# A change to a kernel

A Trainium2 kernel in Tile for eight cores. Each change is traced through the code before it is run; then its result is given, and at the end why.

## The inputs

From the reference program:

~~~python
D_MODEL = 1024
BATCH = 1
SEQ = 256
DEPTH = 2
CHUNK = 64
Q_BLOCK = 128
ROPE_BASE = 10000.0
EPS = 1e-6
MLA_HEADS = 8
MLA_NOPE = 64
MLA_ROPE = 32
MLA_V = 64
MLA_Q_LORA = 256
MLA_KV_LORA = 128
FOX_HEADS = 8
FOX_DIM = 64
RET_HEADS = 4
RET_QK = 256
RET_V = 512
N_GROUPS = 4
EXPERTS_PER_GROUP = 8
N_EXPERTS = N_GROUPS * EXPERTS_PER_GROUP
TOP_K = 2
D_EXPERT = 512
MOE_BLOCK = 128
N_EVEN = (DEPTH + 1) // 2
N_ODD = DEPTH // 2
EVEN_IN = MLA_Q_LORA + MLA_KV_LORA + MLA_ROPE + 3 * FOX_HEADS * FOX_DIM + FOX_HEADS
EVEN_MIX = MLA_HEADS * MLA_V + FOX_HEADS * FOX_DIM
ODD_IN = 2 * RET_HEADS * RET_QK + 2 * RET_HEADS * RET_V
ODD_MIX = RET_HEADS * RET_V
kernel_name = 'hybrid_mla_fox_retention_hmoe'
_drawn_inputs = setup_float32
def setup_float32(seed: int = 0) -> dict:
    key = jax.random.key(0)
    ks = jax.random.split(key, 24)
    nrm = lambda k, shape, fan_in: jax.random.normal(k, shape, jnp.float32) * (fan_in ** -0.5)
    gain = lambda k, shape: 1.0 + 0.02 * jax.random.normal(k, shape, jnp.float32)
    return {
        'x': jax.random.normal(ks[0], (BATCH, SEQ, D_MODEL), jnp.float32),
        'ln_mix_e': gain(ks[1], (N_EVEN, D_MODEL)),
        'w_in_e': nrm(ks[2], (N_EVEN, D_MODEL, EVEN_IN), D_MODEL),
        'ln_q_e': gain(ks[3], (N_EVEN, MLA_Q_LORA)),
        'w_uq_e': nrm(ks[4], (N_EVEN, MLA_Q_LORA, MLA_HEADS * (MLA_NOPE + MLA_ROPE)), MLA_Q_LORA),
        'ln_kv_e': gain(ks[5], (N_EVEN, MLA_KV_LORA)),
        'w_ukv_e': nrm(ks[6], (N_EVEN, MLA_KV_LORA, MLA_HEADS * (MLA_NOPE + MLA_V)), MLA_KV_LORA),
        'b_f_e': 3.0 + 0.5 * jax.random.normal(ks[7], (N_EVEN, FOX_HEADS), jnp.float32),
        'w_out_e': nrm(ks[8], (N_EVEN, EVEN_MIX, D_MODEL), EVEN_MIX),
        'ln_mix_o': gain(ks[9], (N_ODD, D_MODEL)),
        'w_in_o': nrm(ks[10], (N_ODD, D_MODEL, ODD_IN), D_MODEL),
        'w_out_o': nrm(ks[11], (N_ODD, ODD_MIX, D_MODEL), ODD_MIX),
        'ln_ffn': gain(ks[12], (DEPTH, D_MODEL)),
        'w_rg': nrm(ks[13], (DEPTH, D_MODEL, N_GROUPS), D_MODEL),
        'b_rg': 0.01 * jax.random.normal(ks[14], (DEPTH, N_GROUPS), jnp.float32),
        'w_re': nrm(ks[15], (DEPTH, D_MODEL, N_EXPERTS), D_MODEL),
        'b_re': 0.01 * jax.random.normal(ks[16], (DEPTH, N_EXPERTS), jnp.float32),
        'w_gate': nrm(ks[17], (DEPTH, N_EXPERTS, D_MODEL, D_EXPERT), D_MODEL),
        'w_up': nrm(ks[18], (DEPTH, N_EXPERTS, D_MODEL, D_EXPERT), D_MODEL),
        'w_down': nrm(ks[19], (DEPTH, N_EXPERTS, D_EXPERT, D_MODEL), D_EXPERT),
        'ln_f': gain(ks[20], (D_MODEL,)),
    }
def setup_float32(seed=0):
    import zlib
    import numpy as np
    out = dict(_drawn_inputs(seed))
    spreads = {}
    factors = {'ln_q_e': 3.503, 'ln_f': 8.715, 'b_rg': 3.245, 'b_re': 3.544}
    for name, (base, spread) in spreads.items():
        noise = np.random.default_rng([zlib.crc32(name.encode()), seed]).standard_normal(out[name].shape)
        drawn = base * np.exp(spread * noise) if base else spread * noise
        out[name] = __import__('jax').numpy.asarray(drawn.astype(out[name].dtype))
    for name, factor in factors.items():
        out[name] = (out[name] * factor).astype(out[name].dtype)
    return out
def setup_inputs():
    return {k: jnp.asarray(v).astype(jnp.bfloat16) for k, v in setup_float32(0).items()}
~~~

## The kernel

This version passes the check below. Parts that the changes do not touch are left out, as marked.

~~~python
import numpy as np
import concourse.bass as bass
from concourse import mybir
BF = mybir.dt.bfloat16
F32 = mybir.dt.float32
I32 = mybir.dt.int32
ALU = mybir.AluOpType
ACT = mybir.ActivationFunctionType
AX = mybir.AxisListType
GROUPS = [list(range(8))]
EPS = 1e-6
NEG = -1e30
C = 32
LIMIT = C
DEPTH = 3
def input_shard_spec():
    e = (None, ("core_a", "core_b", "hbm"), None, None)
    return {"w_gate": e, "w_up": e, "w_down": e}
def _const_tables():
    p = np.arange(128)
    f = {}
    f["ident"] = np.eye(128)
# ... lines 23 to 30 left out
    co, si = np.tile(np.cos(ang), (2, 1)), np.tile(np.sin(ang), (2, 1))
# ... lines 32 to 45 left out
BF_NAMES = ["ident", "upper", "chunkmask", "causal", "stackI", "pair"]
def kernel(tc, ins, outs):
# ... lines 48 to 61 left out
    ):
        TAGS = {
            "xin": "m0", "wq1": "m0", "xg": "m1", "wk1": "m1", "xgl": "m2", "sqj": "m2", "wv1": "m2", "wc": "m3", "wg1": "m3",
            "hv": "m4", "ag1": "m5", "Ys": "m5", "XT": "m4", "wqkv": "m6", "wo1": "m6",
            "c32": "hallt", "hall": "hallt", "cn": "m4", "X2": "m4", "Ys2": "m5", "sg2": "f0", "P2": "f1", "Pw2": "f2", "hid2": "f3", "PwT2": "h3", "ml": "f0", "xf0": "f0", "xf1": "f1", "xf2": "f2", "xf3": "f3", "tCq": "f0", "qa": "f1", "tSq": "f1", "kc": "f2", "tCk": "f2", "sq2": "f3", "tSk": "f3", "fall": "m4",
            "roq": "g0", "k32": "g0", "q32": "g1", "rok": "g1", "z": "g2", "og": "g2", "za": "g3", "sqo": "g3",
            "cum": "g4", "v1": "g4", "onef": "g5", "ST": "g5", "fin": "g6", "hf32": "g6",
            "wout": "h0", "sgl": "h0", "P0": "h1", "P1": "h2", "PT0": "h3", "PT1": "h4",
        }
        def T(shape, dt, name):
            return sb.tile(shape, dt, name=name, tag=TAGS.get(name, name))
        def bank(dt=F32):
            return pp.tile([128, 512] if dt == F32 else [128, 1024], dt, name="bank", tag="bank")
        xin = T([128, 2, 1024], BF, "xin")
# ... lines 76 to 78 left out
        bfc = T([128, 5, 128], BF, "bfc")
        w_in = ins["w_in_e"][0].rearrange("(p k) n -> p k n", k=8)
        wc = T([128, 8, 416], BF, "wc")
        wqkv = T([128, 8, 3, 64], BF, "wqkv")
        wf8 = T([128, 8, 8], BF, "wf8")
        wuq = T([128, 2, 96], BF, "wuq")
        wukv = T([128, 128], BF, "wukv")
        bfb = T([66, 1], BF, "bfb")
        mlat = T([128, 3, 256], F32, "mlat")
        wout = T([128, 1024], BF, "wout")
        x_own = T([32, 1024], BF, "x_own")
# ... lines 90 to 103 left out
        ident = identt[:]
# ... lines 105 to 108 left out
        def after(d, name):
            tc.add_manual_dep(d.ins, name, mybir.DependencyInfo(mybir.DependencyClass.Sync, mybir.DependencyReason.DATA),
                              reason="order of the bulk loads")
        small = []
        def bulk(out, in_, gate=None):
            d = ld(out=out, in_=in_)
            if len(bulk_log) >= DEPTH:
                after(d, bulk_log[-DEPTH].ins.name)
            if gate is not None:
                after(d, gate.ins.name)
            bulk_log.append(d)
            for o, i in small[:3]:
                ld(out=o, in_=i)
            del small[:3]
        def load_in(t, src, gate=None):
            v = src.rearrange("(p k) n -> p k n", k=8)
            for j in range(2):
                bulk(t[:, 4 * j:4 * j + 4, :], v[:, 4 * j:4 * j + 4, :], gate)
        def load_g(l, e, gate=None):
            wg = wp.tile([128, 8, 512], BF, name="wg", tag="wg")
            load_in(wg, ins["w_gate"][l, e], gate)
            return wg
        def load_u(l, e, gate=None):
            wu = wp.tile([128, 8, 512], BF, name="wu", tag="wu")
            load_in(wu, ins["w_up"][l, e], gate)
            return wu
        def load_gu(l, e, gate=None):
            return load_g(l, e, gate), load_u(l, e, gate)
        def load_dn(l, e, gate=None):
            wd = wp.tile([128, 4, 1024], BF, name="wd", tag="wd")
            v = ins["w_down"][l, e].rearrange("(k p) n -> p k n", p=128)
            for j in range(2):
                bulk(wd[:, 2 * j:2 * j + 2, :], v[:, 2 * j:2 * j + 2, :], gate)
            return wd
# ... lines 143 to 165 left out
        def act(out, in_, func, **kw):
            d = nc.scalar.activation(out, in_, func, **kw)
            tc.add_manual_dep(d.ins, act_state["set"].name, order, reason="table set")
            act_state["last"] = d
            return d
        def act_set(i):
            ins_ = mybir.InstLoadActFuncSet(act_func_set_id=i, name=nc.get_next_instruction_name(),
                                            engine=mybir.EngineType.Activation)
            nc.scalar.add_instruction(ins_)
            if act_state["last"] is not None:
                tc.add_manual_dep(ins_, act_state["last"].ins.name, order, reason="table set")
            act_state["set"] = ins_
# ... lines 178 to 180 left out
        ones = T([128, 128], BF, "ones")
# ... lines 182 to 186 left out
        onef = T([66, 256], F32, "onef")
# ... lines 188 to 196 left out
        lnF = T([128, 43], F32, "lnF")
        wkp = T([128, 8, 64], BF, "wkp")
# ... lines 199 to 201 left out
        wf64 = T([128, 8, 64], BF, "wf64")
# ... lines 203 to 205 left out
        bfp = T([66, 1], F32, "bfp")
        nc.gpsimd.tensor_copy(bfp[0:2, :], bfb[0:2, :])
        wuq2 = T([128, 2, 2, 128], BF, "wuq2")
# ... lines 209 to 217 left out
        nc.gpsimd.tensor_copy(wr[:], wr_bf[:])
        def rsqrt(out, in_, scale=1.0):
            act(out, in_, ACT.Ln, bias=eps_t[0:out.shape[0], :], scale=scale)
            act(out, out, ACT.Exp, scale=-0.5)
        mm = nc.tensor.matmul
        pw = bank()
        for _ in range(24):
            mm(pw[:, 0:128], ones[:], ones[:], start=True, stop=True)
        xgh = T([128, 8, 256], BF, "xg")
        ms = T([128, 2], F32, "ms")
        rsc = T([128, 2], F32, "rsc")
        ec = T([128, 2], F32, "ec")
        sqj = T([128, 1024], BF, "sqj")
        xfs = []
        for tt in range(2):
            pt = bank(BF)
            for k in range(8):
                nc.tensor.transpose(pt[:, k * 128:(k + 1) * 128], xin[:, tt, :].rearrange("p (q k) -> p k q", k=8)[:, k, :], ident)
            for j in range(2):
                xf = T([128, 4, 128], F32, "xf%d" % (2 * tt + j))
                nc.vector.tensor_tensor(xf[:], pt[:, j * 512:(j + 1) * 512].rearrange("p (k t) -> p k t", k=4),
                                        lnT[:, 4 * j:4 * j + 4].unsqueeze(2).to_broadcast([128, 4, 128]), op=ALU.mult)
                nc.scalar.copy(xgh[:, 4 * j:4 * j + 4, tt * 128:(tt + 1) * 128], xf[:])
                xfs.append((tt, j, xf))
        for tt in range(2):
            nc.scalar.activation(sqj[:], xin[:, tt, :], ACT.Square, scale=1.0 / 32, accum_out=ms[:, tt:tt + 1])
        rsqrt(rsc[:], ms[:])
        xgl = T([128, 8, 256], BF, "xgl")
        for tt, j, xf in xfs:
            sl = (slice(None), slice(4 * j, 4 * j + 4), slice(tt * 128, (tt + 1) * 128))
            nc.vector.tensor_tensor(xgl[sl], xf[:], xgh[sl], op=ALU.subtract)
        nc.vector.tensor_scalar(ec[:], ms[:], EPS, EPS, op0=ALU.add, op1=ALU.mult)
        dgf = T([128, 2, 2, 128], F32, "dgf")
        for tt in range(2):
            nc.vector.tensor_scalar(dgf[:, 0, tt, :], identf[:], rsc[:, tt:tt + 1], None, op0=ALU.mult)
            nc.vector.tensor_scalar(dgf[:, 1, tt, :], identf[:], ec[:, tt:tt + 1], None, op0=ALU.mult)
        xhl = (xgh, xgl)
        pkv = bank()
        pqs = [bank(), bank()]
        pX = bank()
        pY = bank()
        def mm_X():
            for k in range(8):
                for j in range(2):
                    mm(pX[64 * j:64 * j + 64, 0:256], wqkv[:, k, j, :], xgh[:, k, :], start=k == 0, stop=k == 7, skip_group_check=True)
        def mm_Y(i):
            for k in range(8):
                for j, w in enumerate((wf64, wkp)):
                    mm(pY[64 * j:64 * j + 64, 0:256], w[:, k, :], xhl[i][:, k, :], start=i == 0 and k == 0, stop=i == 1 and k == 7,
                       skip_group_check=True)
        def mm_kv(i):
            for k in range(8):
                mm(pkv[:, 0:256], wc[:, k, 256:384], xhl[i][:, k, :], start=i == 0 and k == 0, stop=i == 1 and k == 7,
                   skip_group_check=True)
        def mm_q(i, m):
            for k in range(8):
                mm(pqs[m][:, 0:256], wc[:, k, m * 128:(m + 1) * 128], xhl[i][:, k, :], start=i == 0 and k == 0,
                   stop=i == 1 and k == 7, skip_group_check=True)
        prow = bank()
        pm2 = bank()
        mm_q(0, 0)
        mm_q(0, 1)
        mm_kv(0)
        for j in range(2):
            for tt in range(2):
                mm(prow[:, j * 256 + tt * 128:j * 256 + (tt + 1) * 128], onesf[:], dgf[:, j, tt, :], start=True, stop=True)
        rs = T([128, 512], F32, "rs")
        nc.vector.tensor_copy(rs[:], prow[:])
        rsb = rs[:, 0:256]
        epsx = rs[:, 256:512]
        mm_kv(1)
        mm_q(1, 0)
        mm_q(1, 1)
        sq2 = T([128, 3, 256], BF, "sq2")
        ones256 = T([128, 128], BF, "ones256")
        nc.gpsimd.memset(ones256[:], 1.0 / 256)
        ones128 = T([128, 128], BF, "ones128")
        nc.gpsimd.memset(ones128[:], 1.0 / 128)
        nc.gpsimd.tensor_copy(lnF[:, 40:43], lnT[:, 40:43])
        ml = T([128, 2, 256], F32, "ml")
        c32 = T([128, 3, 256], F32, "c32")
        cn = T([128, 2, 3, 256], BF, "cn")
        nc.scalar.activation(sq2[:, 2, :], pkv[:, 0:256], ACT.Square)
        for m in range(2):
            nc.scalar.activation(sq2[:, m, :], pqs[m][:, 0:256], ACT.Square)
        mm_Y(0)
        mm(pm2[:, 256:512], ones128[:], sq2[:, 2, :], start=True, stop=True, skip_group_check=True)
        for m in range(2):
            mm(pm2[:, 0:256], ones256[:], sq2[:, m, :], start=m == 0, stop=m == 1, skip_group_check=True)
        mm_Y(1)
        for mi in (1, 0):
            nc.vector.tensor_tensor(ml[:, mi, :], pm2[:, mi * 256:(mi + 1) * 256], epsx, op=ALU.add)
            act(ml[:, mi, :], ml[:, mi, :], ACT.Ln)
            act(ml[:, mi, :], ml[:, mi, :], ACT.Exp, scale=-0.5)
        for j, src, mi in ((2, pkv[:, 0:256], 1), (0, pqs[0][:, 0:256], 0), (1, pqs[1][:, 0:256], 0)):
            nc.vector.scalar_tensor_tensor(c32[:, j, :], src, lnF[:, 40 + j:41 + j], ml[:, mi, :], op0=ALU.mult, op1=ALU.mult)
            nc.scalar.copy(cn[:, 0, j, :], c32[:, j, :])
            nc.vector.tensor_tensor(cn[:, 1, j, :], c32[:, j, :], cn[:, 0, j, :], op=ALU.subtract)
        mm_X()
        pvf = prow
        for tt in range(2):
            for k in range(8):
                mm(pvf[:, tt * 64:(tt + 1) * 64], xgh[:, k, tt * 128:(tt + 1) * 128], wqkv[:, k, 2, :], start=k == 0, stop=k == 7,
                   skip_group_check=True)
        xres = T([128, 8, 32], F32, "xres")
        pxo = bank()
        for k in range(8):
            mm(pxo[:, k * 32:(k + 1) * 32], x_own[:].rearrange("p (q k) -> p k q", k=8)[:, k, :], ident[0:32, 0:32], start=True, stop=True)
# ... lines 326 to 329 left out
        crow = T([66, 256], BF, "crow")
        zz, zb, cu = z[0:2, :], za[0:2, :], cum[0:2, :]
        nc.vector.tensor_tensor(zz, pY[0:2, 0:256], rs[0:2, 0:256], op=ALU.mult)
        nc.vector.tensor_scalar(zz, zz, bfp[0:2, :], None, op0=ALU.add)
        nc.scalar.activation(zb, zz, ACT.Abs)
        act(zb, zb, ACT.Exp, scale=-1.0)
        act(zb, zb, ACT.Ln, bias=1.0)
        nc.vector.scalar_tensor_tensor(zz, zz, 0.0, zb, op0=ALU.min, op1=ALU.subtract)
        nc.vector.tensor_tensor_scan(cu, onef[0:2, :], zz, 0.0, op0=ALU.mult, op1=ALU.add)
        nc.vector.tensor_copy(cumt[0:2, :], cu)
        nc.vector.scalar_tensor_tensor(crow[0:2, :], cumt[0:2, :], nm[0:2, :], cu, op0=ALU.mult, op1=ALU.add)
        qfT = T([64, 256], BF, "qfT")
        kfT = T([64, 256], BF, "kfT")
        nc.vector.scalar_tensor_tensor(qfT[:], pX[0:64, 0:256], 0.125, rs[0:64, 0:256], op0=ALU.mult, op1=ALU.mult)
        nc.vector.tensor_tensor(kfT[:], pX[64:128, 0:256], rs[64:128, 0:256], op=ALU.mult)
        vf = T([128, 2, 64], BF, "vf")
        for tt in range(2):
            nc.vector.tensor_scalar(vf[:, tt, :], pvf[:, tt * 64:(tt + 1) * 64], rsc[:, tt:tt + 1], None, op0=ALU.mult)
        kT = T([128, 2, 256], BF, "kT")
        qT = T([128, 2, 256], BF, "qT")
        k32 = T([128, 256], F32, "k32")
        q32 = T([128, 256], F32, "q32")
        kc = T([128, 256], F32, "kc")
        nc.gpsimd.tensor_tensor(kc[64:128, :], mlat[64:128, 2, :], rs[64:128, 0:256], op=ALU.mult)
        nc.vector.tensor_tensor(k32[64:128, :], pY[64:128, 0:256], kc[64:128, :], op=ALU.mult)
        pk = bank()
        for i in range(2):
            mm(pk[0:64, 0:256], wukv[:, 0:64], cn[:, i, 2, :], start=i == 0, stop=i == 1)
        pva = pk
        for tt in range(2):
            mm(pva[:, 256 + tt * 64:256 + (tt + 1) * 64], cn[:, 0, 2, tt * 128:(tt + 1) * 128], wukv[:, 64:128], start=True, stop=True)
        pq2 = bank()
        for j in range(2):
            for m in range(2):
                for i in range(2):
                    mm(pq2[:, j * 256:(j + 1) * 256], wuq2[:, j, m, :], cn[:, i, m, :], start=m == 0 and i == 0, stop=m == 1 and i == 1)
        nc.scalar.copy(k32[0:64, :], pk[0:64, 0:256])
        va = T([128, 2, 64], BF, "va")
        nc.scalar.copy(va[:], pva[:, 256:384].rearrange("p (t d) -> p t d", t=2))
        nc.scalar.copy(kT[:, 0, :], k32[:])
        nc.gpsimd.tensor_tensor(kT[:, 1, :], k32[:], kT[:, 0, :], op=ALU.subtract)
        qa = T([128, 2, 256], F32, "qa")
        nc.vector.tensor_tensor(qa[:], pq2[:].rearrange("p (j t) -> p j t", j=2), mlat[:, 0:2, :], op=ALU.mult)
        nc.vector.tensor_tensor(q32[:], qa[:, 0, :], qa[:, 1, :], op=ALU.add)
        nc.scalar.copy(qT[:, 0, :], q32[:])
        nc.vector.tensor_tensor(qT[:, 1, :], q32[:], qT[:, 0, :], op=ALU.subtract)
        nc.vector.tensor_copy(xres[:].rearrange("p k t -> p (k t)"), pxo[:, 0:256])
# ... lines 377 to 382 left out
        for a, (qk, vv, mask) in enumerate(kinds):
# ... lines 384 to 392 left out
            P = T([128, 384], BF, "P%d" % a)
# ... lines 394 to 405 left out
        for a, (qk, vv, mask) in enumerate(kinds):
            P, dgs = soft[a]
            pT = bank()
            PT = T([128, 384], BF, "PT%d" % a)
# ... lines 410 to 426 left out
        def load_wino(name, off, gate):
            wino_l[name] = T([128, 8, 256], BF, name)
            bulk(wino_l[name][:], wino[:, :, off], gate)
            return wino_l[name]
        ysend = T([128, 2, 1026], BF, "ysend")
        yrecv = T([128, 2, 1026], BF, "yrecv")
        def evac_y(banks, add=False):
            for i, (tt, n, pb) in enumerate(banks):
                dst = ysend[:, tt, 0:1024].rearrange("p (k q) -> p k q", k=8)[:, :, 64 * n:64 * n + 64]
                src = pb[:].rearrange("p (q k) -> p k q", k=8)
                if add:
                    nc.vector.tensor_tensor(dst, src, dst, op=ALU.add)
                elif i % 2 == 0:
                    nc.vector.tensor_copy(dst, src)
                else:
                    nc.scalar.copy(dst, src)
        trig = []
        def exchange(w):
            with tc.collective(replica_groups=GROUPS, shared_outs=[yrecv[:]], sems=1) as cc:
                (r,) = cc.sems
                inc = cc.remote_dma_broadcast_einops(
                    yrecv[:, :, 0:w], ysend[:, :, 0:w], remote_sem=r, rearrange="R (S t) a f -> S (R t) a f")
                trig.append(cc.last_trigger)
                cc.wait_inc(r, inc, acquire=[yrecv[:]])
        def reduce_y(fold):
            pr = bank()
            for k in range(8):
                for a in range(2):
                    mm(pr[:, k * 32 + 16 * a:k * 32 + 16 * a + 16], yrecv[:, a, k * 128:(k + 1) * 128], fold[a],
                       start=True, stop=True, skip_group_check=True)
            return pr
        def warm(n, lhsT, rhs):
            pj = bank()
            for _ in range(n):
                mm(pj[0:lhsT.shape[-1], 0:rhs.shape[-1]], lhsT, rhs, start=True, stop=True)
        def allgather(buf, src, **pat):
            with tc.collective(replica_groups=GROUPS, shared_outs=[buf[:]], sems=1) as cc:
                (r,) = cc.sems
                inc = cc.remote_dma_broadcast_einops(buf[:], src, remote_sem=r, **pat)
                trig.append(cc.last_trigger)
                cc.wait_inc(r, inc, acquire=[buf[:]])
        nsq = T([128, 8, 32], BF, "nsq")
# ... lines 469 to 472 left out
        def add_residual(fold=plain_fold):
            pr = reduce_y(fold)
            nc.vector.tensor_tensor(xres[:], pr[:, 0:256].rearrange("p (k t) -> p k t", k=8), xres[:], op=ALU.add)
        def norm_own(g0, out):
            nc.scalar.activation(nsq[:], xres[:], ACT.Square)
            nc.vector.tensor_tensor(xgn[:], xres[:], lnT[:, g0:g0 + 8].unsqueeze(2).to_broadcast([128, 8, 32]), op=ALU.mult)
            pn = bank()
            for k in range(8):
                mm(pn[:, 0:32], ones1k[:], nsq[:, k, :], start=k == 0, stop=k == 7)
            rsqrt(rsn[:], pn[:, 0:32])
            nc.vector.tensor_tensor(out, xgn[:], rsn[:].unsqueeze(1).to_broadcast([128, 8, 32]), op=ALU.mult)
        xgb = T([128, 8, 32], BF, "xgb")
        hsend = T([32, 1056], BF, "hsend")
        hall = T([128, 2, 1056], BF, "hall")
        brb = T([32, 2, 36], F32, "brb")
        pbr = bank()
        mm(pbr[0:32, 0:72], ones[0:1, 0:32], br[:].rearrange("p l n -> p (l n)"), start=True, stop=True)
        nc.vector.tensor_copy(brb[:].rearrange("p l n -> p (l n)"), pbr[0:32, 0:72])
        def moe(l, gu, dn, after_ag):
# ... lines 492 to 503 left out
            for k in range(8):
                nc.tensor.transpose(ph[0:32, k * 128:(k + 1) * 128], xgb[:, k, :], ident)
            L = T([32, 36], F32, "L")
            s8 = T([32, 8], F32, "s8")
# ... lines 508 to 525 left out
            nc.scalar.activation(hsend[:, 512:1024], ph[0:32, 512:1024], ACT.Copy, scale=rq)
            act(ee[:], emf, ACT.Exp, bias=s8[:, 2:3])
            nc.vector.scalar_tensor_tensor(ee[:], emf, m8[:, 1:2], ee[:], op0=ALU.is_ge, op1=ALU.mult, accum_out=s8[:, 3:4])
            nc.vector.reciprocal(s8[:, 5:6], s8[:, 3:4])
# ... lines 530 to 548 left out
            def moe_round(rd):
                P = T([128, 8, C], BF, "Pm")
# ... lines 551 to 557 left out
                XT = T([128, 8, 128], BF, "XT")
# ... lines 559 to 597 left out
                for mh in range(2):
                    for n in range(2):
                        for m in (2 * mh, 2 * mh + 1):
                            for e in range(4):
                                mm(pyb[n][32 * e:32 * e + 32, :], hid[:, e, m, :], dn[e][:, m, n * 512:(n + 1) * 512],
                                   start=m == 0, stop=m == 3, skip_group_check=True)
                for n in range(2):
                    nc.vector.tensor_copy(Ys[:, n * 512:n * 512 + 256], pyb[n][:, 0:256])
                    nc.scalar.copy(Ys[:, n * 512 + 256:n * 512 + 512], pyb[n][:, 256:512])
# ... lines 607 to 665 left out
        yb = []
        for tt in range(2):
# ... lines 668 to 677 left out
        def rest1():
            t1 = trig[-1]
            dn0.append(load_dn(0, 3, t1))
            load_wino("wq1", bass.ds(head * 256, 256), t1)
            load_wino("wk1", bass.ds(head * 256 + 1024, 256), t1)
            load_wino("wv1", bass.ds(pid * 256 + 2048, 256), t1)
            load_wino("wg1", bass.ds(pid * 256 + 4096, 256), t1)
            bulk(wo1[:], ins["w_out_o"][0][bass.ds(pid * 256, 256), :].rearrange("(k p) n -> p k n", p=128), t1)
            bulk(rett[:], ret_blob[:, :, :], t1)
            bulk(decay[:], dec_blob[bass.ds(head, 1), :, :].rearrange("a p n -> p (a n)"), t1)
        wo1 = T([128, 2, 1024], BF, "wo1")
        rett = T([128, 2, 256], F32, "rett")
        cosr, sinr = rett[:, 0, :], rett[:, 1, :]
        decay = T([128, 384], F32, "decay")
        moe(0, gu0, dn0, rest1)
        wq1, wk1, wv1, wg1 = (wino_l[n] for n in ("wq1", "wk1", "wv1", "wg1"))
        wg10 = load_g(1, 0, trig[-1])
        add_residual()
# ... lines 696 to 700 left out
        gu1 = [(wg10, load_u(1, 0, trig[-1]))] + [load_gu(1, e, trig[-1]) for e in range(1, 3)]
        warm(6, h1[:, 7, :], wq1[:, 0:2, :].rearrange("p k n -> p (k n)"))
        hv = T([128, 8, 256], BF, "hv")
        agv = ag1[:].rearrange("p r (k a t) -> p k a r t", k=8, a=2)
# ... lines 705 to 708 left out
        for nm_, w in (("q", wq1), ("k", wk1)):
# ... lines 710 to 720 left out
            nc.gpsimd.tensor_tensor(ro[:, 1, :], tS[:, 0, :], tC[:, 1, :], op=ALU.add)
            rot.append(ro)
        v1 = T([128, 2, 256], BF, "v1")
        for tt in range(2):
            pv_ = bank()
            for k in range(8):
                mm(pv_[:, 0:256], hv[:, k, tt * 128:(tt + 1) * 128], wv1[:, k, :], start=k == 0, stop=k == 7)
            nc.scalar.copy(v1[:, tt, :], pv_[:, 0:256])
# ... lines 729 to 732 left out
        sgl = T([128, 2, 256], F32, "sgl")
        act(sgl[:], psg[:].rearrange("p (m t) -> p m t", m=2), ACT.Silu)
        act_set(6)
        ro_q, ro_k = rot
        pS = bank()
        for m in range(2):
            mm(pS[:, 0:256], ro_k[:, m, 0:128], ro_q[:, m, :], start=m == 0, stop=m == 1)
        for m in range(2):
            mm(pS[:, 256:384], ro_k[:, m, 128:256], ro_q[:, m, 128:256], start=m == 0, stop=m == 1)
        ST = T([128, 384], BF, "ST")
        nc.vector.tensor_tensor(ST[:], pS[:, 0:384], decay[:], op=ALU.mult)
        po1 = bank()
        for mv in range(2):
            dst = po1[:, mv * 256:(mv + 1) * 256]
            mm(dst, v1[:, 0, mv * 128:(mv + 1) * 128], ST[:, 0:256], start=True, stop=False, skip_group_check=True)
            mm(dst[:, 128:256], v1[:, 1, mv * 128:(mv + 1) * 128], ST[:, 256:384], start=False, stop=True, skip_group_check=True)
        po1v = po1[:].rearrange("p (m t) -> p m t", m=2)
        sqo = T([128, 2, 256], BF, "sqo")
        nc.scalar.activation(sqo[:], po1v, ACT.Square)
        og = T([128, 2, 256], BF, "og")
        nc.vector.tensor_tensor(og[:], po1v, sgl[:], op=ALU.mult)
        pno = bank()
        for tt in range(2):
# ... lines 756 to 758 left out
        nc.vector.tensor_copy(ysend[:, :, 1024:1025], pnv)
        nc.vector.tensor_tensor(ysend[:, :, 1025:1026], pnv, ysend[:, :, 1024:1025], op=ALU.subtract)
        yb = []
        for tt in range(2):
            for n in range(2):
                pb = bank()
                for m in range(2):
                    mm(pb[:], og[:, m, tt * 128:(tt + 1) * 128], wo1[:, m, n * 512:(n + 1) * 512], start=m == 0, stop=m == 1)
                yb.append((tt, n, pb))
        evac_y(yb)
        exchange(1026)
        gu1.append(load_gu(1, 3, trig[-1]))
        warm(5, ysend[:, 1, 896:1024], ysend[:, 1, 0:512])
        dn1 = []
        pss = bank()
# ... lines 774 to 781 left out
        def rest3():
            for e in range(4):
                dn1.append(load_dn(1, e, trig[-1]))
        moe(1, gu1, dn1, rest3)
        add_residual()
        fin = T([128, 8, 32], BF, "fin")
        norm_own(32, fin[:])
        fb = T([32, 1024], BF, "fb")
# ... lines 790 to 799 left out
        fall = T([128, 2, 1024], BF, "fall")
# ... lines 801 to 804 left out
~~~

## The check

Each version is built for the chip and then run in the instruction-level simulator with its race detector on. The run must end, and the outputs must be finite and agree with the reference within bounds. A version can fail by a data race, a semaphore race, a deadlock, NaN or inf, wrong values, a read of memory that it has not written, or a refusal by the build. The simulator fills memory that was never written with NaN and refuses most reads of bytes that still belong to an earlier tile. Tile gives a tile its slot at its first write; tiles of one tag take their slots in the order in which the code first writes them, while other ready work may be reordered; a deadlock over slots is found when the kernel is built.

## Change 1, to the kernel above

~~~diff
--- before.py
+++ after.py
@@ -61,9 +61,10 @@
         tc.psum_pool(name="pp", bufs=8) as pp,
     ):
         TAGS = {
-            "xin": "m0", "wq1": "m0", "xg": "m1", "wk1": "m1", "xgl": "m2", "sqj": "m2", "wv1": "m2", "wc": "m3", "wg1": "m3",
+            "xin": "m0", "wq1": "m0", "xg": "m1", "wk1": "m1", "xgl": "m2", "sqj": "m4", "wv1": "m2", "wc": "m3", "wg1": "m3",
             "hv": "m4", "ag1": "m5", "Ys": "m5", "XT": "m4", "wqkv": "m6", "wo1": "m6",
-            "c32": "hallt", "hall": "hallt", "cn": "m4", "X2": "m4", "Ys2": "m5", "sg2": "f0", "P2": "f1", "Pw2": "f2", "hid2": "f3", "PwT2": "h3", "ml": "f0", "xf0": "f0", "xf1": "f1", "xf2": "f2", "xf3": "f3", "tCq": "f0", "qa": "f1", "tSq": "f1", "kc": "f2", "tCk": "f2", "sq2": "f3", "tSk": "f3", "fall": "m4",
+            "c32": "hallt", "hall": "hallt", "cn": "m4", "X2": "m4", "Ys2": "m5", "sg2": "f0", "P2": "f1", "Pw2": "f2", "hid2": "f3", "PwT2": "h3", "mlat": "rettm", "rett": "rettm", "rs": "rsd", "decay": "rsd", "x_own": "xofb", "fb": "xofb", "dgf": "hsd", "hsend": "hsd",
+            "sg00": "wf64", "sg01": "wkp", "sg10": "wuq2", "ml": "f0", "xf0": "f0", "xf1": "f1", "xf2": "f2", "xf3": "f3", "tCq": "f0", "qa": "f1", "tSq": "f1", "kc": "f2", "tCk": "f2", "sq2": "f3", "tSk": "f3", "fall": "m4",
             "roq": "g0", "k32": "g0", "q32": "g1", "rok": "g1", "z": "g2", "og": "g2", "za": "g3", "sqo": "g3",
             "cum": "g4", "v1": "g4", "onef": "g5", "ST": "g5", "fin": "g6", "hf32": "g6",
             "wout": "h0", "sgl": "h0", "P0": "h1", "P1": "h2", "PT0": "h3", "PT1": "h4",
@@ -125,7 +126,7 @@
             for j in range(2):
                 bulk(t[:, 4 * j:4 * j + 4, :], v[:, 4 * j:4 * j + 4, :], gate)
         def load_g(l, e, gate=None):
-            wg = wp.tile([128, 8, 512], BF, name="wg", tag="wg")
+            wg = wp.tile([128, 8, 512], BF, name="wg", tag="wg", bufs=5)
             load_in(wg, ins["w_gate"][l, e], gate)
             return wg
         def load_u(l, e, gate=None):
@@ -221,31 +222,34 @@
             act(out, out, ACT.Exp, scale=-0.5)
         mm = nc.tensor.matmul
         pw = bank()
-        for _ in range(24):
+        for _ in range(22):
             mm(pw[:, 0:128], ones[:], ones[:], start=True, stop=True)
         xgh = T([128, 8, 256], BF, "xg")
+        xgl = T([128, 8, 256], BF, "xgl")
         ms = T([128, 2], F32, "ms")
         rsc = T([128, 2], F32, "rsc")
         ec = T([128, 2], F32, "ec")
         sqj = T([128, 1024], BF, "sqj")
         xfs = []
-        for tt in range(2):
-            pt = bank(BF)
-            for k in range(8):
-                nc.tensor.transpose(pt[:, k * 128:(k + 1) * 128], xin[:, tt, :].rearrange("p (q k) -> p k q", k=8)[:, k, :], ident)
-            for j in range(2):
+        for j in range(2):
+            for tt in range(2):
+                pt = bank(BF)
+                for k in range(4):
+                    nc.tensor.transpose(pt[:, k * 128:(k + 1) * 128],
+                                        xin[:, tt, :].rearrange("p (q k) -> p k q", k=8)[:, 4 * j + k, :], ident)
                 xf = T([128, 4, 128], F32, "xf%d" % (2 * tt + j))
-                nc.vector.tensor_tensor(xf[:], pt[:, j * 512:(j + 1) * 512].rearrange("p (k t) -> p k t", k=4),
+                sl = (slice(None), slice(4 * j, 4 * j + 4), slice(tt * 128, (tt + 1) * 128))
+                nc.vector.tensor_tensor(xf[:], pt[:, 0:512].rearrange("p (k t) -> p k t", k=4),
                                         lnT[:, 4 * j:4 * j + 4].unsqueeze(2).to_broadcast([128, 4, 128]), op=ALU.mult)
-                nc.scalar.copy(xgh[:, 4 * j:4 * j + 4, tt * 128:(tt + 1) * 128], xf[:])
-                xfs.append((tt, j, xf))
+                nc.scalar.copy(xgh[sl], xf[:])
+                xfs.append((sl, xf))
+        for _ in range(12):
+            mm(pw[:, 0:128], ones[:], ones[:], start=True, stop=True)
+        for sl, xf in xfs:
+            nc.vector.tensor_tensor(xgl[sl], xf[:], xgh[sl], op=ALU.subtract)
         for tt in range(2):
             nc.scalar.activation(sqj[:], xin[:, tt, :], ACT.Square, scale=1.0 / 32, accum_out=ms[:, tt:tt + 1])
         rsqrt(rsc[:], ms[:])
-        xgl = T([128, 8, 256], BF, "xgl")
-        for tt, j, xf in xfs:
-            sl = (slice(None), slice(4 * j, 4 * j + 4), slice(tt * 128, (tt + 1) * 128))
-            nc.vector.tensor_tensor(xgl[sl], xf[:], xgh[sl], op=ALU.subtract)
         nc.vector.tensor_scalar(ec[:], ms[:], EPS, EPS, op0=ALU.add, op1=ALU.mult)
         dgf = T([128, 2, 2, 128], F32, "dgf")
         for tt in range(2):
@@ -254,40 +258,19 @@
         xhl = (xgh, xgl)
         pkv = bank()
         pqs = [bank(), bank()]
-        pX = bank()
-        pY = bank()
-        def mm_X():
-            for k in range(8):
-                for j in range(2):
-                    mm(pX[64 * j:64 * j + 64, 0:256], wqkv[:, k, j, :], xgh[:, k, :], start=k == 0, stop=k == 7, skip_group_check=True)
-        def mm_Y(i):
-            for k in range(8):
-                for j, w in enumerate((wf64, wkp)):
-                    mm(pY[64 * j:64 * j + 64, 0:256], w[:, k, :], xhl[i][:, k, :], start=i == 0 and k == 0, stop=i == 1 and k == 7,
-                       skip_group_check=True)
-        def mm_kv(i):
-            for k in range(8):
-                mm(pkv[:, 0:256], wc[:, k, 256:384], xhl[i][:, k, :], start=i == 0 and k == 0, stop=i == 1 and k == 7,
-                   skip_group_check=True)
-        def mm_q(i, m):
-            for k in range(8):
-                mm(pqs[m][:, 0:256], wc[:, k, m * 128:(m + 1) * 128], xhl[i][:, k, :], start=i == 0 and k == 0,
-                   stop=i == 1 and k == 7, skip_group_check=True)
+        lat = [(pqs[0], slice(0, 128)), (pqs[1], slice(128, 256)), (pkv, slice(256, 384))]
+        for i in range(2):
+            for h in range(2):
+                for pz, c in lat:
+                    for k in range(4 * h, 4 * h + 4):
+                        mm(pz[:, 0:256], wc[:, k, c], xhl[i][:, k, :], start=i == 0 and k == 0, stop=i == 1 and k == 7)
         prow = bank()
-        pm2 = bank()
-        mm_q(0, 0)
-        mm_q(0, 1)
-        mm_kv(0)
         for j in range(2):
             for tt in range(2):
                 mm(prow[:, j * 256 + tt * 128:j * 256 + (tt + 1) * 128], onesf[:], dgf[:, j, tt, :], start=True, stop=True)
         rs = T([128, 512], F32, "rs")
         nc.vector.tensor_copy(rs[:], prow[:])
-        rsb = rs[:, 0:256]
         epsx = rs[:, 256:512]
-        mm_kv(1)
-        mm_q(1, 0)
-        mm_q(1, 1)
         sq2 = T([128, 3, 256], BF, "sq2")
         ones256 = T([128, 128], BF, "ones256")
         nc.gpsimd.memset(ones256[:], 1.0 / 256)
@@ -297,32 +280,27 @@
         ml = T([128, 2, 256], F32, "ml")
         c32 = T([128, 3, 256], F32, "c32")
         cn = T([128, 2, 3, 256], BF, "cn")
-        nc.scalar.activation(sq2[:, 2, :], pkv[:, 0:256], ACT.Square)
+        kc = T([128, 256], F32, "kc")
+        nc.gpsimd.tensor_tensor(kc[64:128, :], mlat[64:128, 2, :], rs[64:128, 0:256], op=ALU.mult)
         for m in range(2):
             nc.scalar.activation(sq2[:, m, :], pqs[m][:, 0:256], ACT.Square)
+        nc.scalar.activation(sq2[:, 2, :], pkv[:, 0:256], ACT.Square)
+        pY = bank()
+        def mm_Y(i):
+            for k in range(8):
+                for j, w in enumerate((wf64, wkp)):
+                    mm(pY[64 * j:64 * j + 64, 0:256], w[:, k, :], xhl[i][:, k, :], start=i == 0 and k == 0, stop=i == 1 and k == 7,
+                       skip_group_check=True)
         mm_Y(0)
-        mm(pm2[:, 256:512], ones128[:], sq2[:, 2, :], start=True, stop=True, skip_group_check=True)
+        pm2 = bank()
         for m in range(2):
             mm(pm2[:, 0:256], ones256[:], sq2[:, m, :], start=m == 0, stop=m == 1, skip_group_check=True)
+        mm(pm2[:, 256:512], ones128[:], sq2[:, 2, :], start=True, stop=True, skip_group_check=True)
         mm_Y(1)
-        for mi in (1, 0):
-            nc.vector.tensor_tensor(ml[:, mi, :], pm2[:, mi * 256:(mi + 1) * 256], epsx, op=ALU.add)
-            act(ml[:, mi, :], ml[:, mi, :], ACT.Ln)
-            act(ml[:, mi, :], ml[:, mi, :], ACT.Exp, scale=-0.5)
-        for j, src, mi in ((2, pkv[:, 0:256], 1), (0, pqs[0][:, 0:256], 0), (1, pqs[1][:, 0:256], 0)):
-            nc.vector.scalar_tensor_tensor(c32[:, j, :], src, lnF[:, 40 + j:41 + j], ml[:, mi, :], op0=ALU.mult, op1=ALU.mult)
-            nc.scalar.copy(cn[:, 0, j, :], c32[:, j, :])
-            nc.vector.tensor_tensor(cn[:, 1, j, :], c32[:, j, :], cn[:, 0, j, :], op=ALU.subtract)
-        mm_X()
-        pvf = prow
-        for tt in range(2):
-            for k in range(8):
-                mm(pvf[:, tt * 64:(tt + 1) * 64], xgh[:, k, tt * 128:(tt + 1) * 128], wqkv[:, k, 2, :], start=k == 0, stop=k == 7,
-                   skip_group_check=True)
-        xres = T([128, 8, 32], F32, "xres")
-        pxo = bank()
-        for k in range(8):
-            mm(pxo[:, k * 32:(k + 1) * 32], x_own[:].rearrange("p (q k) -> p k q", k=8)[:, k, :], ident[0:32, 0:32], start=True, stop=True)
+        nc.vector.tensor_tensor(ml[:], pm2[:].rearrange("p (m t) -> p m t", m=2),
+                                epsx.unsqueeze(1).to_broadcast([128, 2, 256]), op=ALU.add)
+        act(ml[:], ml[:], ACT.Ln)
+        act(ml[:], ml[:], ACT.Exp, scale=-0.5)
         z = T([66, 256], F32, "z")
         za = T([66, 256], F32, "za")
         cum = T([66, 256], F32, "cum")
@@ -330,50 +308,66 @@
         crow = T([66, 256], BF, "crow")
         zz, zb, cu = z[0:2, :], za[0:2, :], cum[0:2, :]
         nc.vector.tensor_tensor(zz, pY[0:2, 0:256], rs[0:2, 0:256], op=ALU.mult)
-        nc.vector.tensor_scalar(zz, zz, bfp[0:2, :], None, op0=ALU.add)
-        nc.scalar.activation(zb, zz, ACT.Abs)
+        nc.scalar.activation(zb, zz, ACT.Abs, bias=bfp[0:2, :])
         act(zb, zb, ACT.Exp, scale=-1.0)
         act(zb, zb, ACT.Ln, bias=1.0)
-        nc.vector.scalar_tensor_tensor(zz, zz, 0.0, zb, op0=ALU.min, op1=ALU.subtract)
-        nc.vector.tensor_tensor_scan(cu, onef[0:2, :], zz, 0.0, op0=ALU.mult, op1=ALU.add)
+        for n, (j, src, mi) in enumerate(((2, pkv, 1), (0, pqs[0], 0), (1, pqs[1], 0))):
+            nc.vector.scalar_tensor_tensor(c32[:, j, :], src[:, 0:256], lnF[:, 40 + j:41 + j], ml[:, mi, :], op0=ALU.mult, op1=ALU.mult)
+            nc.scalar.copy(cn[:, 0, j, :], c32[:, j, :])
+            if n == 0:
+                nc.vector.tensor_scalar(zz, zz, bfp[0:2, :], 0.0, op0=ALU.add, op1=ALU.min)
+            (nc.gpsimd if n < 2 else nc.vector).tensor_tensor(cn[:, 1, j, :], c32[:, j, :], cn[:, 0, j, :], op=ALU.subtract)
+            if n == 1:
+                nc.vector.tensor_tensor(zz, zz, zb, op=ALU.subtract)
+                nc.vector.tensor_tensor_scan(cu, onef[0:2, :], zz, 0.0, op0=ALU.mult, op1=ALU.add)
         nc.vector.tensor_copy(cumt[0:2, :], cu)
         nc.vector.scalar_tensor_tensor(crow[0:2, :], cumt[0:2, :], nm[0:2, :], cu, op0=ALU.mult, op1=ALU.add)
+        pX = bank()
+        for k in range(8):
+            for j in range(2):
+                mm(pX[64 * j:64 * j + 64, 0:256], wqkv[:, k, j, :], xgh[:, k, :], start=k == 0, stop=k == 7, skip_group_check=True)
+        pvf = prow
+        for tt in range(2):
+            for k in range(8):
+                mm(pvf[:, tt * 64:(tt + 1) * 64], xgh[:, k, tt * 128:(tt + 1) * 128], wqkv[:, k, 2, :], start=k == 0, stop=k == 7,
+                   skip_group_check=True)
+        pk = bank()
+        for i in range(2):
+            mm(pk[0:64, 0:256], wukv[:, 0:64], cn[:, i, 2, :], start=i == 0, stop=i == 1)
+        for tt in range(2):
+            mm(pk[:, 256 + tt * 64:256 + (tt + 1) * 64], cn[:, 0, 2, tt * 128:(tt + 1) * 128], wukv[:, 64:128], start=True, stop=True)
+        xres = T([128, 8, 32], F32, "xres")
+        pxo = bank()
+        for k in range(8):
+            mm(pxo[:, k * 32:(k + 1) * 32], x_own[:].rearrange("p (q k) -> p k q", k=8)[:, k, :], ident[0:32, 0:32], start=True, stop=True)
+        pq2 = bank()
+        for j in range(2):
+            for n, (m, i) in enumerate(((0, 0), (0, 1), (1, 0), (1, 1))):
+                mm(pq2[:, j * 256:(j + 1) * 256], wuq2[:, j, m, :], cn[:, i, m, :], start=n == 0, stop=n == 3)
         qfT = T([64, 256], BF, "qfT")
         kfT = T([64, 256], BF, "kfT")
         nc.vector.scalar_tensor_tensor(qfT[:], pX[0:64, 0:256], 0.125, rs[0:64, 0:256], op0=ALU.mult, op1=ALU.mult)
         nc.vector.tensor_tensor(kfT[:], pX[64:128, 0:256], rs[64:128, 0:256], op=ALU.mult)
         vf = T([128, 2, 64], BF, "vf")
         for tt in range(2):
-            nc.vector.tensor_scalar(vf[:, tt, :], pvf[:, tt * 64:(tt + 1) * 64], rsc[:, tt:tt + 1], None, op0=ALU.mult)
+            nc.scalar.activation(vf[:, tt, :], pvf[:, tt * 64:(tt + 1) * 64], ACT.Copy, scale=rsc[:, tt:tt + 1])
         kT = T([128, 2, 256], BF, "kT")
         qT = T([128, 2, 256], BF, "qT")
         k32 = T([128, 256], F32, "k32")
         q32 = T([128, 256], F32, "q32")
-        kc = T([128, 256], F32, "kc")
-        nc.gpsimd.tensor_tensor(kc[64:128, :], mlat[64:128, 2, :], rs[64:128, 0:256], op=ALU.mult)
         nc.vector.tensor_tensor(k32[64:128, :], pY[64:128, 0:256], kc[64:128, :], op=ALU.mult)
-        pk = bank()
-        for i in range(2):
-            mm(pk[0:64, 0:256], wukv[:, 0:64], cn[:, i, 2, :], start=i == 0, stop=i == 1)
-        pva = pk
-        for tt in range(2):
-            mm(pva[:, 256 + tt * 64:256 + (tt + 1) * 64], cn[:, 0, 2, tt * 128:(tt + 1) * 128], wukv[:, 64:128], start=True, stop=True)
-        pq2 = bank()
-        for j in range(2):
-            for m in range(2):
-                for i in range(2):
-                    mm(pq2[:, j * 256:(j + 1) * 256], wuq2[:, j, m, :], cn[:, i, m, :], start=m == 0 and i == 0, stop=m == 1 and i == 1)
-        nc.scalar.copy(k32[0:64, :], pk[0:64, 0:256])
-        va = T([128, 2, 64], BF, "va")
-        nc.scalar.copy(va[:], pva[:, 256:384].rearrange("p (t d) -> p t d", t=2))
-        nc.scalar.copy(kT[:, 0, :], k32[:])
-        nc.gpsimd.tensor_tensor(kT[:, 1, :], k32[:], kT[:, 0, :], op=ALU.subtract)
+        nc.gpsimd.tensor_copy(kT[64:128, 0, :], k32[64:128, :])
+        nc.gpsimd.tensor_tensor(kT[64:128, 1, :], k32[64:128, :], kT[64:128, 0, :], op=ALU.subtract)
         qa = T([128, 2, 256], F32, "qa")
         nc.vector.tensor_tensor(qa[:], pq2[:].rearrange("p (j t) -> p j t", j=2), mlat[:, 0:2, :], op=ALU.mult)
+        nc.scalar.copy(kT[0:64, 0, :], pk[0:64, 0:256])
         nc.vector.tensor_tensor(q32[:], qa[:, 0, :], qa[:, 1, :], op=ALU.add)
         nc.scalar.copy(qT[:, 0, :], q32[:])
+        nc.vector.tensor_tensor(kT[0:64, 1, :], pk[0:64, 0:256], kT[0:64, 0, :], op=ALU.subtract)
         nc.vector.tensor_tensor(qT[:, 1, :], q32[:], qT[:, 0, :], op=ALU.subtract)
-        nc.vector.tensor_copy(xres[:].rearrange("p k t -> p (k t)"), pxo[:, 0:256])
+        va = T([128, 2, 64], BF, "va")
+        nc.scalar.copy(va[:], pk[:, 256:384].rearrange("p (t d) -> p t d", t=2))
+        nc.scalar.copy(xres[:].rearrange("p k t -> p (k t)"), pxo[:, 0:256])
         po = bank()
         mixT = T([128, 256], BF, "mixT")
         offq = (0, 128)
@@ -442,11 +436,12 @@
                     nc.scalar.copy(dst, src)
         trig = []
         def exchange(w):
-            with tc.collective(replica_groups=GROUPS, shared_outs=[yrecv[:]], sems=1) as cc:
-                (r,) = cc.sems
+            with tc.collective(replica_groups=GROUPS, shared_outs=[yrecv[:]], sems=2) as cc:
+                r, snt = cc.sems
                 inc = cc.remote_dma_broadcast_einops(
-                    yrecv[:, :, 0:w], ysend[:, :, 0:w], remote_sem=r, rearrange="R (S t) a f -> S (R t) a f")
+                    yrecv[:, :, 0:w], ysend[:, :, 0:w], remote_sem=r, local_sem=snt, rearrange="R (S t) a f -> S (R t) a f")
                 trig.append(cc.last_trigger)
+                cc.wait_inc(snt, nc.gpsimd.remote_dma_broadcast_local_sem_inc, acquire_for_writing=[ysend[:]], block_collective=True)
                 cc.wait_inc(r, inc, acquire=[yrecv[:]])
         def reduce_y(fold):
             pr = bank()
@@ -460,10 +455,11 @@
             for _ in range(n):
                 mm(pj[0:lhsT.shape[-1], 0:rhs.shape[-1]], lhsT, rhs, start=True, stop=True)
         def allgather(buf, src, **pat):
-            with tc.collective(replica_groups=GROUPS, shared_outs=[buf[:]], sems=1) as cc:
-                (r,) = cc.sems
-                inc = cc.remote_dma_broadcast_einops(buf[:], src, remote_sem=r, **pat)
+            with tc.collective(replica_groups=GROUPS, shared_outs=[buf[:]], sems=2) as cc:
+                r, snt = cc.sems
+                inc = cc.remote_dma_broadcast_einops(buf[:], src, remote_sem=r, local_sem=snt, **pat)
                 trig.append(cc.last_trigger)
+                cc.wait_inc(snt, nc.gpsimd.remote_dma_broadcast_local_sem_inc, acquire_for_writing=[src], block_collective=True)
                 cc.wait_inc(r, inc, acquire=[buf[:]])
         nsq = T([128, 8, 32], BF, "nsq")
         xgn = T([128, 8, 32], F32, "xgn")
@@ -484,6 +480,7 @@
         xgb = T([128, 8, 32], BF, "xgb")
         hsend = T([32, 1056], BF, "hsend")
         hall = T([128, 2, 1056], BF, "hall")
+        hsend_w = bfc[:].rearrange("p n c -> p (n c)")[:, 0:512]
         brb = T([32, 2, 36], F32, "brb")
         pbr = bank()
         mm(pbr[0:32, 0:72], ones[0:1, 0:32], br[:].rearrange("p l n -> p (l n)"), start=True, stop=True)
@@ -503,6 +500,7 @@
             ph = bank(BF)
             for k in range(8):
                 nc.tensor.transpose(ph[0:32, k * 128:(k + 1) * 128], xgb[:, k, :], ident)
+            warm(5, hsend_w[:, 0:128], hsend_w[:])
             L = T([32, 36], F32, "L")
             s8 = T([32, 8], F32, "s8")
             m8 = T([32, 8], F32, "m8")
@@ -523,7 +521,7 @@
             nc.vector.max(m8[:], emf)
             nc.vector.tensor_scalar(s8[:, 2:3], m8[:, 0:1], -1.0, None, op0=ALU.mult)
             nc.vector.reciprocal(s8[:, 4:5], s8[:, 1:2])
-            nc.scalar.activation(hsend[:, 512:1024], ph[0:32, 512:1024], ACT.Copy, scale=rq)
+            nc.vector.tensor_scalar(hsend[:, 512:1024], ph[0:32, 512:1024], rq, None, op0=ALU.mult)
             act(ee[:], emf, ACT.Exp, bias=s8[:, 2:3])
             nc.vector.scalar_tensor_tensor(ee[:], emf, m8[:, 1:2], ee[:], op0=ALU.is_ge, op1=ALU.mult, accum_out=s8[:, 3:4])
             nc.vector.reciprocal(s8[:, 5:6], s8[:, 3:4])
@@ -601,9 +599,8 @@
                             for e in range(4):
                                 mm(pyb[n][32 * e:32 * e + 32, :], hid[:, e, m, :], dn[e][:, m, n * 512:(n + 1) * 512],
                                    start=m == 0, stop=m == 3, skip_group_check=True)
-                for n in range(2):
-                    nc.vector.tensor_copy(Ys[:, n * 512:n * 512 + 256], pyb[n][:, 0:256])
-                    nc.scalar.copy(Ys[:, n * 512 + 256:n * 512 + 512], pyb[n][:, 256:512])
+                nc.vector.tensor_copy(Ys[:, 0:512], pyb[0][:])
+                nc.scalar.copy(Ys[:, 512:1024], pyb[1][:])
                 for n in range(2):
                     for tt in range(2):
                         pb = bank()
@@ -685,20 +682,25 @@
             bulk(wo1[:], ins["w_out_o"][0][bass.ds(pid * 256, 256), :].rearrange("(k p) n -> p k n", p=128), t1)
             bulk(rett[:], ret_blob[:, :, :], t1)
             bulk(decay[:], dec_blob[bass.ds(head, 1), :, :].rearrange("a p n -> p (a n)"), t1)
+            gate1.append(load_g(1, 0, t1))
+        gate1 = []
         wo1 = T([128, 2, 1024], BF, "wo1")
         rett = T([128, 2, 256], F32, "rett")
         cosr, sinr = rett[:, 0, :], rett[:, 1, :]
         decay = T([128, 384], F32, "decay")
         moe(0, gu0, dn0, rest1)
         wq1, wk1, wv1, wg1 = (wino_l[n] for n in ("wq1", "wk1", "wv1", "wg1"))
-        wg10 = load_g(1, 0, trig[-1])
+        up1 = [load_u(1, 0, trig[-1])]
         add_residual()
         h1 = T([128, 8, 32], BF, "h1")
         norm_own(8, h1[:])
         act_set(18)
         ag1 = T([128, 8, 256], BF, "ag1")
         allgather(ag1, h1[:].rearrange("p k t -> p (k t)"), repeat="R p f -> S p R f")
-        gu1 = [(wg10, load_u(1, 0, trig[-1]))] + [load_gu(1, e, trig[-1]) for e in range(1, 3)]
+        for e in range(1, 3):
+            gate1.append(load_g(1, e, trig[-1]))
+            up1.append(load_u(1, e, trig[-1]))
+        gate1.append(load_g(1, 3, trig[-1]))
         warm(6, h1[:, 7, :], wq1[:, 0:2, :].rearrange("p k n -> p (k n)"))
         hv = T([128, 8, 256], BF, "hv")
         agv = ag1[:].rearrange("p r (k a t) -> p k a r t", k=8, a=2)
@@ -720,12 +722,6 @@
             nc.gpsimd.tensor_tensor(ro[:, 0, :], tC[:, 0, :], tS[:, 1, :], op=ALU.subtract)
             nc.gpsimd.tensor_tensor(ro[:, 1, :], tS[:, 0, :], tC[:, 1, :], op=ALU.add)
             rot.append(ro)
-        v1 = T([128, 2, 256], BF, "v1")
-        for tt in range(2):
-            pv_ = bank()
-            for k in range(8):
-                mm(pv_[:, 0:256], hv[:, k, tt * 128:(tt + 1) * 128], wv1[:, k, :], start=k == 0, stop=k == 7)
-            nc.scalar.copy(v1[:, tt, :], pv_[:, 0:256])
         psg = bank()
         for m in range(2):
             for k in range(8):
@@ -733,24 +729,39 @@
         sgl = T([128, 2, 256], F32, "sgl")
         act(sgl[:], psg[:].rearrange("p (m t) -> p m t", m=2), ACT.Silu)
         act_set(6)
+        v1 = T([128, 2, 256], BF, "v1")
         ro_q, ro_k = rot
         pS = bank()
-        for m in range(2):
-            mm(pS[:, 0:256], ro_k[:, m, 0:128], ro_q[:, m, :], start=m == 0, stop=m == 1)
-        for m in range(2):
-            mm(pS[:, 256:384], ro_k[:, m, 128:256], ro_q[:, m, 128:256], start=m == 0, stop=m == 1)
         ST = T([128, 384], BF, "ST")
-        nc.vector.tensor_tensor(ST[:], pS[:, 0:384], decay[:], op=ALU.mult)
+        for tt in range(2):
+            pv_ = bank()
+            for k in range(8):
+                mm(pv_[:, 0:256], hv[:, k, tt * 128:(tt + 1) * 128], wv1[:, k, :], start=k == 0, stop=k == 7)
+            nc.scalar.copy(v1[:, tt, :], pv_[:, 0:256])
+            if tt == 0:
+                for m in range(2):
+                    mm(pS[:, 0:256], ro_k[:, m, 0:128], ro_q[:, m, :], start=m == 0, stop=m == 1)
+                for m in range(2):
+                    mm(pS[:, 256:384], ro_k[:, m, 128:256], ro_q[:, m, 128:256], start=m == 0, stop=m == 1)
+                nc.vector.tensor_tensor(ST[:], pS[:, 0:384], decay[:], op=ALU.mult)
         po1 = bank()
         for mv in range(2):
             dst = po1[:, mv * 256:(mv + 1) * 256]
             mm(dst, v1[:, 0, mv * 128:(mv + 1) * 128], ST[:, 0:256], start=True, stop=False, skip_group_check=True)
             mm(dst[:, 128:256], v1[:, 1, mv * 128:(mv + 1) * 128], ST[:, 256:384], start=False, stop=True, skip_group_check=True)
         po1v = po1[:].rearrange("p (m t) -> p m t", m=2)
+        og = T([128, 2, 256], BF, "og")
+        nc.vector.tensor_tensor(og[:], po1v, sgl[:], op=ALU.mult)
         sqo = T([128, 2, 256], BF, "sqo")
         nc.scalar.activation(sqo[:], po1v, ACT.Square)
-        og = T([128, 2, 256], BF, "og")
-        nc.vector.tensor_tensor(og[:], po1v, sgl[:], op=ALU.mult)
+        warm(3, hsend_w[:, 0:128], hsend_w[:])
+        yb = []
+        for tt in range(2):
+            for n in range(2):
+                pb = bank()
+                for m in range(2):
+                    mm(pb[:], og[:, m, tt * 128:(tt + 1) * 128], wo1[:, m, n * 512:(n + 1) * 512], start=m == 0, stop=m == 1)
+                yb.append((tt, n, pb))
         pno = bank()
         for tt in range(2):
             for mv in range(2):
@@ -758,18 +769,12 @@
         pnv = pno[:, 0:2].unsqueeze(2)
         nc.vector.tensor_copy(ysend[:, :, 1024:1025], pnv)
         nc.vector.tensor_tensor(ysend[:, :, 1025:1026], pnv, ysend[:, :, 1024:1025], op=ALU.subtract)
-        yb = []
-        for tt in range(2):
-            for n in range(2):
-                pb = bank()
-                for m in range(2):
-                    mm(pb[:], og[:, m, tt * 128:(tt + 1) * 128], wo1[:, m, n * 512:(n + 1) * 512], start=m == 0, stop=m == 1)
-                yb.append((tt, n, pb))
         evac_y(yb)
         exchange(1026)
-        gu1.append(load_gu(1, 3, trig[-1]))
+        up1.append(load_u(1, 3, trig[-1]))
+        gu1 = list(zip(gate1, up1))
         warm(5, ysend[:, 1, 896:1024], ysend[:, 1, 0:512])
-        dn1 = []
+        dn1 = [load_dn(1, e, trig[-1]) for e in range(2)]
         pss = bank()
         for j in range(2):
             mm(pss[:, 0:2], pairm, yrecv[:, :, 1024 + j], start=j == 0, stop=j == 1)
@@ -780,7 +785,7 @@
             nc.vector.tensor_scalar(fold1[:, a, :], stackI, rso[:, a:a + 1], None, op0=ALU.mult)
         add_residual((fold1[:, 0, :], fold1[:, 1, :]))
         def rest3():
-            for e in range(4):
+            for e in range(2, 4):
                 dn1.append(load_dn(1, e, trig[-1]))
         moe(1, gu1, dn1, rest3)
         add_residual()
~~~

### Trace

1. Hunks in order.
 - TAGS: `sqj` moves from m2 to m4. `mlat`/`rett`, `rs`/`decay`, `x_own`/`fb` and `dgf`/`hsend` become pairs. `sg00`, `sg01`, `sg10` join the tags wf64, wkp, wuq2.
 - `wg` gets `bufs=5`.
 - Prologue: half-size transposes into four `pt`, `xgl` before the squares, 12 later writes to `pw`.
 - Latent matmuls: one loop over `lat`, without `skip_group_check`; `kc` earlier; `pm2` read whole.
 - Forget gate: Abs takes the bias; the minimum and subtraction sit inside the `cn` loop.
 - `pX`, `pvf`, `pk`, `pxo`, `pq2` move; `kT` is built in halves; `vf` and `xres` go to ScalarE.
 - `exchange` and `allgather` get a second semaphore `snt`.
 - `hsend_w` is a view of `bfc` for `warm`; `hsend[:, 512:1024]` goes to VectorE; `Ys` copies are whole banks.
 - Layer-1 loads split into `gate1`, `up1`, `dn1`; `v1`, `pS`, `og`, `sqo`, `yb`, `pno` are reordered.

2. Tag pairs. Is a first tile still needed after its partner's first write? `mlat` is last read by `qa`, and `rett` is first written in `rest1`. `rs` is last read by `kfT` and its neighbours, all in attention; `decay` is loaded in `rest1`. `dgf` is last read by the `prow` matmuls, and `hsend` belongs to `moe`. `x_own` ends at `pxo`; `fb` is at the very end. Each first tile's accesses precede its partner's first write in the code, so each slot wait points backwards.

3. Tag m4. Its early order is `sqj`, then `cn`. `sqj` has only its two Square writes, which precede `cn[:, 0, 2, :]` in code. `xgl` alone is then first in m2, with `wv1` after it. In f2 the order is `xf2`, `kc`: the `xgl` subtraction, the last reader of `xf2`, comes before `kc`. In f3, `xf3` precedes `sq2` likewise; in f0, `xf0` precedes `ml`. `sg00` and its fellows are in unseen lines of `moe_round`; the weights they follow are last read at `mm_Y` and `pq2`, before any `moe`.

4. Space. The fifth `wg` costs 8·512·2 = 8192 bytes if the pool's own count is 4 (that line is left out). Sharing returns 2048 (`rett`), 1536 (`decay`), 2048 (`fb`) and 2048 (the smaller of `dgf` 2048 and `hsend` 2112), which is 7680, plus three `sg` tiles of unseen size. The total cannot be formed, but net growth is at most 512 bytes less those tiles.

5. PSUM slots, eight banks. Prologue: `pw` lives through the 12 late writes beside four `pt`, which is 5. Next `pqs[0]`, `pqs[1]`, `pkv`, `prow`, then `pY`, `pm2`: 6 live, with `pw` and the `pt` finished in program order. At `pX` the survivors are `prow` (as `pvf`) and `pY`; `pk`, `pxo`, `pq2` make 6. In the retention part `yb` holds 4 and `pno` is a fifth; `po1` was last read by `sqo`, and the `warm` bank has no reader. No first write needs a bank whose release lies later in the code.

6. Accumulation flags in `lat`. For i=0, h=0: `pqs[0]` k=0..3 with start at k=0, then `pqs[1]`, then `pkv`. For h=1, k=4..7 without start. For i=1, h=0: no start, since i=0 is required. Last: i=1, k=7 stops. Does interleaving lose a partial sum? The PSUM page of the Trainium skill says `first_mm` clears bits over one bank and the written quadrants only; the three groups sit in three banks. Each bank gets one start and 16 matmuls. A check that tracks groups by bank sees one open group in each.

7. `pm2`. Columns 0:256 run m=0 start, m=1 stop, and only then does 256:512 start. The second start clears bits of a finished group, and the data stays. `ml` then takes q in half 0 and kv in half 1, and the consumer uses `mi` 1 for `pkv` and 0 for both `pqs`, which agrees with `ones256` and `ones128`. The add has one PSUM input (`pm2`) and one SBUF broadcast.

8. Transposes. `pt[:, k*128...]` for k=0..3 takes source column block `4 * j + k`; the multiply uses `lnT[:, 4*j:4*j+4]`, and `sl` selects the same four k and the same tt. First trip j=0, tt=0: k 0..3, columns 0:128. Last j=1, tt=1: k 4..7, columns 128:256. The whole of `xgh` and `xgl` is written before `lat`. The pairs are unit-step and even.

9. Forget gate. Abs now computes |zz + bfp|, equal to the former value. At n=0 VectorE overwrites `zz` with min(zz + bfp, 0); Abs reads the unbiased `zz` earlier in code, so Tile's write-after-read edge protects it. At n=1 `zz - zb` follows, then the scan. Result min(z,0) − ln(1+exp(−|z|)), as before.

10. `kT`. Are all rows written? GpSimd copies rows 64:128 from `k32[64:128]`, ScalarE rows 0:64 from `pk`. The residual half is GpSimd for 64:128 and VectorE for 0:64, reading `pk` once from PSUM. GpSimd touches only SBUF here. Rows 0:64 of `k32` are now unwritten: does anything read them? The printed readers take `k32[64:128, :]` only. `pva` and `rsb` vanish; no printed line still uses either name. ScalarE's `va` copy and VectorE's residual both read `pk`, and Tile serializes same-bank accesses by two engines.

11. `vf`: Copy with `scale=rsc[:, tt:tt + 1]`, a [128,1] operand that ScalarE accepts. `hsend[:, 512:1024]`: VectorE reads bf16 `ph` from PSUM, which the PSUM page allows for any dtype, and writes SBUF.

12. `hsend_w`. `bfc` is [128,5,128], so the flat view has 640 columns, of which 0:512 are taken; its tag is not shared, so the bytes stay its own. Its load is in omitted lines. Could the products overflow? Table order inside `bfc` is unseen; a single table holding −1e30 against 0/1 tables sums to about −1.3e32, inside fp32. The junk bank is never read.

13. Collectives. Before: `sems=1`. Now `snt` counts local completion, and `wait_inc(snt, ..., acquire_for_writing=[src], block_collective=True)` holds later writes of the source until the send is done. Each collective context takes its own pair, and the two waits use different semaphores, so neither count is met by the other's increments. The wait comes after the trigger, so it does not block its own sender. The builder's treatment of these arguments is not printed.

14. Layer-1 loads. At `rest1` four `wg` of layer 0 are live and `gate1[0]` takes the fifth slot, so no wait. `gate1[1]` and later, and `up1[0]`, wait for tiles whose last reads are in `moe(0)`, earlier in the code. The three-back bulk chain points backwards too. The early two `dn1` reuse `wd` slots of `dn0`, finished in `moe(0)`. `gate1` ends as experts 0,1,2,3, `up1` as 0,1,2,3, `dn1` as 0,1 then 2,3 through `rest3`; `zip` pairs them properly. `gate1 = []` is executed before `moe` calls `rest1`.

15. Retention. `pS` is first written after the first `pv_`; `ST` follows `onef` in g5. `po1` waits on `v1` and `ST`, both written. `ysend[:, :, 1024:1026]` is written before `exchange(1026)`. `Ys` columns 0:512 and 512:1024 come from `pyb[0]` and `pyb[1]`, full coverage.

16. Weighing: no printed line yields a fault. The riskiest new access is the reuse of send buffers and shared slots around the collectives, closed by the `acquire_for_writing` wait on `snt`; next is the fifth `wg` slot, nearly paid for by the sharing. The forecast is a pass, with the left-out tile sizes and the collective arguments as the residual doubt.

Verdict before the run: it passes the check (chance of passing: 80 in 100).

### Result

The version passed the check.

## Why change 1 passed

A near version deadlocked:

~~~text
concourse.bass_interp.DeadlockException: Deadlock detected!
Tile sqj_247 (needed by I-296, InstActivation from kernel.py::251) is waiting for a slot of tag 'm2' of pool 'sb' (bufs=1); all of that tag's slots are held by xgl_243.
If the tiles on a line above must be live at the same time, raise bufs= for their tag or give some of them another tag.
Core 0, ins I-297, InstActivation from kernel.py::251 deadlocked waiting for instruction I-296, InstActivation from kernel.py::251 to complete in instruction I-297
Core 0, ins I-298, InstActivation from kernel.py::168 deadlocked waiting for instruction I-296, InstActivation from kernel.py::251 to complete in instruction I-298
[cut]
~~~

From that version to this one:

~~~diff
--- before.py
+++ after.py
@@ -62,5 +62,5 @@
     ):
         TAGS = {
-            "xin": "m0", "wq1": "m0", "xg": "m1", "wk1": "m1", "xgl": "m2", "sqj": "m2", "wv1": "m2", "wc": "m3", "wg1": "m3",
+            "xin": "m0", "wq1": "m0", "xg": "m1", "wk1": "m1", "xgl": "m2", "sqj": "m4", "wv1": "m2", "wc": "m3", "wg1": "m3",
             "hv": "m4", "ag1": "m5", "Ys": "m5", "XT": "m4", "wqkv": "m6", "wo1": "m6",
             "c32": "hallt", "hall": "hallt", "cn": "m4", "X2": "m4", "Ys2": "m5", "sg2": "f0", "P2": "f1", "Pw2": "f2", "hid2": "f3", "PwT2": "h3", "mlat": "rettm", "rett": "rettm", "rs": "rsd", "decay": "rsd", "x_own": "xofb", "fb": "xofb", "dgf": "hsd", "hsend": "hsd",
~~~

The easiest place to break is the slot of `sqj`. The change writes `xgl` before the two `ACT.Square` activations into `sqj`. With both on m2, as in the near version, the message says that `sqj_247` waits for tag 'm2' (bufs=1), held by `xgl_243`.

The deciding rule: a tile takes its slot at its first write, and the holder gives it up only after its last access. `xgl` is last read by `mm_Y(1)`. It accumulates in `pY` after `mm_Y(0)`, which makes the first write of `pY`. `pY` and `prow` share the tag "bank", so that write comes after the first `prow` matmul on TensorE. The `prow` matmuls need `dgf`, made from `rsc` and `ec`, hence from `ms`, which the Squares produce. The message names only the slot pair and activations queued behind I-296; the path that closes the cycle through the matmuls is read from the printed code and from the order of first writes within one tag.

The only differing line is `"sqj": "m4"`. There `sqj` is followed by `cn`, first written in the `cn[:, 0, j, :]` copies, and nothing reads `sqj`, so its slot is free once the two Squares end. `xgl` is then first on m2, with `wv1` much later.

The kernel before the change shared m2 safely because the Squares preceded the first write of `xgl`.

On a chip. No chip run of this version is shown, and a pass in the simulator leaves that open.

The trace in hindsight. The forecast was right. Step 3 decided it: `sqj` has "only its two Square writes" before `cn`, and `xgl` is alone at the front of m2. It did not say that the moved `xgl` subtractions make the retag necessary, and step 16 ranked the send buffers as riskier.



Step 4 recounts to 7680 bytes returned against 8192, and the pass settles that the kernel fits. Step 12 guessed at the tables in `bfc`, steps 3 and 4 left the `sg` tiles of `moe_round` open, step 13 left the builder's treatment of the `snt` arguments open, and step 14 rested on unprinted layer-0 loads. The pass settles these for the simulator only.

To carry over. When a change moves a tile's first write ahead of another tile of the same single-slot tag, check whether the moved tile's last reader depends, directly or through the order of first writes within a tag, on what the other tile's writer produces.
